# A change to a kernel

A Trainium2 kernel in raw Bass. Each change is traced through the code before it is run; then its result is given, and at the end why.

## The inputs

From the reference program:

~~~python
D_MODEL = 2048
BATCH = 1
SEQ = 512
DEPTH = 2
GRID_W = 64
CTX_LEN = 256
HEAD_DIM = 128
HALF_DIM = HEAD_DIM // 2
AXIS_FREQS = HEAD_DIM // 4
ROPE_THETA = 10000.0
N_HEADS_A = 8
N_KV_A = 2
N_HEADS_B = 8
N_KV_B = 2
G_A = N_HEADS_A // N_KV_A
G_B = N_HEADS_B // N_KV_B
Q_BLOCK = 128
WINDOW = 128
BAND = Q_BLOCK + 2 * WINDOW
ATTN_SCALE = HEAD_DIM ** -0.5
NEG_INF = -1e30
Q_W = (N_HEADS_A + N_HEADS_B) * HEAD_DIM
KV_A_W = N_KV_A * HEAD_DIM
KV_B_W = N_KV_B * HEAD_DIM
KV_W = 2 * KV_A_W + 2 * KV_B_W
ATTN_WIDTH = Q_W
EVEN_IN = Q_W + KV_W + ATTN_WIDTH
POOL_WIDTH = D_MODEL
POOL_SIZES = (2, 4, 8, 16)
N_POOL_GROUPS = len(POOL_SIZES)
POOL_GROUP = POOL_WIDTH // N_POOL_GROUPS
ODD_IN = 2 * POOL_WIDTH
EPS = 1e-6
N_EVEN = (DEPTH + 1) // 2
N_ODD = DEPTH // 2
DEPTH_2 = 1
SB_HEADS = D_MODEL // (2 * HEAD_DIM)
RET_HEADS = D_MODEL // (2 * HEAD_DIM)
SB_WIDTH = SB_HEADS * HEAD_DIM
RET_WIDTH = RET_HEADS * HEAD_DIM
MIX_WIDTH = SB_WIDTH + RET_WIDTH
RET_CHUNK = 128
def setup_inputs(seed=0):
    out = dict(first_inputs(seed))
    for name, value in second_inputs(seed + 1).items():
        if name != "x":
            out[name + "_2"] = value
    return out
def setup_inputs(seed=0):
    import zlib
    import numpy as np
    out = dict(_drawn_inputs(seed))
    spreads = {}
    factors = {'ev_pre_g': 2.772,
     'ev_post_g': 3.002,
     'ev_q_norm': 8.0,
     'ev_k_norm': 8.0,
     'ev_sink': 8.0,
     'od_post_g': 3.659,
     'norm_gain_2': 4.48,
     'sb_q_gain_2': 8.0,
     'sb_k_gain_2': 8.0,
     'ret_norm_gain_2': 8.0}
    for name, (base, spread) in spreads.items():
        noise = np.random.default_rng([zlib.crc32(name.encode()), seed]).standard_normal(out[name].shape)
        drawn = base * np.exp(spread * noise) if base else spread * noise
        out[name] = __import__('jax').numpy.asarray(drawn.astype(out[name].dtype))
    for name, factor in factors.items():
        out[name] = (out[name] * factor).astype(out[name].dtype)
    return out
~~~

## The kernel

This version passes the check below. Parts that the changes do not touch are left out, as marked.

~~~python
from contextlib import ExitStack
import concourse.bass as bass
from concourse import mybir
F32 = mybir.dt.float32
F32R = mybir.dt.float32r
ALU = mybir.AluOpType
ACT = mybir.ActivationFunctionType
AX_X = mybir.AxisListType.X
P = 128
D = 2048
KT = 16
SEQ = 512
CTX = 256
EPS = 1e-6
# ... lines 15 to 31 left out
    def up(self, *keys, by=1):
        self.n += by
        for k in keys:
            self.value[k] = self.n
        return self.sem, by
class Count:
    def then_inc(self, sem, by):
        return self
# ... lines 40 to 46 left out
    def wait_ge(self, sig, key):
        if self.real:
            v = sig.value[key]
            if v > self.past.get(sig.sem.name, 0):
                self.o.wait_ge(sig.sem, v)
                self.past[sig.sem.name] = v
# ... lines 53 to 55 left out
def build(nc, ctx, T, out):
# ... lines 57 to 61 left out
    def place(name, shape, dt, at=None):
# ... lines 63 to 71 left out
    HLO, _ = place("HLO", [P, KT, SEQ], F32R)
    Y, y0 = place("Y", [P, KT, SEQ], F32)
    CT, _ = place("CT", [P, KT, CTX], F32, y0)
    CLO, _ = place("CLO", [P, KT, CTX], F32R, y0)
    CHI, _ = place("CHI", [P, KT, CTX], F32R, y0 + 4 * KT * CTX)
    XN = [place(f"XN{i}", [P, D], F32, h0 + 4 * i * D)[0] for i in range(6)]
    LATE = [place(f"LATE{i}", [P, 4, 256], F32, h0 + 4 * SEQ * (KT + 8 + 2 * i))[0] for i in range(4)]
    NR, NS = 3, 3
# ... lines 80 to 85 left out
    SQ2 = [place(f"SQ{i}", [P, SEQ], F32)[0] for i in range(2)]
    TM, _ = place("TM", [P, SEQ], F32)
    TY, _ = place("TY", [P, SEQ], F32)
    TT_, _ = place("TT", [P, SEQ], F32)
    DUMP, _ = place("DUMP", [P, D], F32, d0)
    RB, _ = place("RB", [P, 6, P], F32, d0 - 2048)
    IDN, _ = place("IDN", [P, P], F32)
    ONE, _ = place("ONE", [P, P], F32)
    CS, _ = place("CS", [P, SEQ], F32)
    SN, _ = place("SN", [P, SEQ], F32)
    MK, _ = place("MK", [P, 3, P], F32)
    COL, _ = place("COL", [P, 304], F32)
    MOD, _ = place("MOD", [P, 3, 48], F32)
    MODX, _ = place("MODX", [P, 32], F32)
    SC, _ = place("SC", [P, 48], F32)
    SM, _ = place("SM", [P, 64], F32)
    s0 = top[0]
    room = end - 32 - s0
    def scratch(name, shape, dt, off):
        size = 4
        for s in shape[1:]:
            size *= s
        assert off + size <= room, (name, off, size, room)
        return place(name, shape, dt, s0 + off)[0]
    K1 = 1024
# ... lines 111 to 114 left out
    PT = scratch("PT", [P, 6, SEQ], F32, 30 * K1)
    QR = scratch("QR", [P, 2, SEQ], F32, 42 * K1)
    MORE = [scratch(f"MORE{i}", [P, 4, 256], F32, 32 * K1 + i * 4 * K1) for i in range(2)]
# ... lines 118 to 124 stand in the diff
    PLO = scratch("PLO", [P, 4, SEQ], F32R, 26112 + 8192)
    RC = scratch("RC", [P, SEQ], F32, 26112 + 16384)
    Q2 = [scratch(f"Q2{i}", [P, 2, SEQ], F32, i * 4 * K1) for i in range(2)]
# ... lines 128 to 134 left out
    WB = [scratch(f"WB{i}", [P, SEQ], F32, 38 * K1 + i * 2 * K1) for i in range(2)]
    TA = [scratch(f"TA{i}", [P, SEQ], F32, 42 * K1 + i * 2 * K1) for i in range(2)]
    TRIR = scratch("TRIR", [P, P], F32R, 46 * K1)
# ... lines 138 to 143 stand in the diff
    G = [[bank("G0"), bank("G1")], [bank("G2"), bank("G3")]]
    S = bank("S", 1024)
    TB = bank("TB")
    OB = bank("OB")
# ... lines 148 to 151 left out
    par, sel, cst, rope, tri, spill, rcd, dkd = map(sig, ("par", "sel", "cst", "rope", "tri", "spill", "rc", "dk"))
    xnd = [sig(f"xn{i}") for i in range(6)]
    back = [sig(f"back{i}") for i in range(4)]
    outd = [sig(f"out{i}") for i in range(4)]
    sigs = raw + mraw + [par, sel, cst, rope, tri, spill, rcd, dkd] + xnd + back + outd
    def on_chip(*names):
        made = [sig(n) for n in names]
        sigs.extend(made)
        return made
    p_col, p_xt, p_stat, p_row, p_cols, p_gemm, p_red, p_score, p_turn, p_pv = on_chip(
        "p_col", "p_xt", "p_stat", "p_row", "p_cols", "p_gemm", "p_red", "p_score", "p_turn", "p_pv")
    p_z, p_cum, p_sv, p_out = on_chip("p_z", "p_cum", "p_sv", "p_out")
    a_intro, a_whi, a_xt, a_sq, a_rs, a_row, a_h, a_ev, a_exp, a_turn, a_silu, a_sqy = on_chip(
        "a_intro", "a_whi", "a_xt", "a_sq", "a_rs", "a_row", "a_h", "a_ev", "a_exp", "a_turn", "a_silu", "a_sqy")
    a_ph, a_st, a_out, a_sum = on_chip("a_ph", "a_st", "a_out", "a_sum")
# ... lines 167 to 174 stand in the diff
    def f(t):
        return t.bitcast(F32)
    def weight(w, n0, nk=KT, k0=0):
        return [w[(k0 + c) * P:(k0 + c + 4) * P, n0:n0 + 256].rearrange("(t p) n -> p t n", p=P)
                for c in range(0, nk, 4)]
    def out_units(w):
        a, b = weight(w, 0), weight(w, 256)
        return [a[:3] + b[:3] + a[3:] + b[3:]] + [weight(w, 256 * i) for i in range(2, 8)]
# ... lines 183 to 202 stand in the diff
    chunks = [c for u in units for c in u]
    first_chunk = [0]
    for u in units:
# ... lines 206 to 217 left out
    mod_jobs = ([("ev", T["ev_mod_w"][0], nb, 0, 0, 160) for nb in range(16, 24)]
                + [("od", T["od_mod_w"][0], nb, 1, 0, 208) for nb in range(24)]
# ... lines 220 to 226 stand in the diff
        return h >= 8
    def kv_of(h):
        return h // 4 if h < 8 else 2 + (h - 8) // 4
    def score_jobs(h, qt):
# ... lines 231 to 234 left out
        lo = 512 - n * P
# ... lines 236 to 238 left out
    def make_plan():
        todo = []
        background = []
        gates = [[], []]
        at = {"load": 0, "split": 0, "use": 0, "unit": 0, "pair": 0}
# ... lines 244 to 246 left out
        def put(*stage):
            todo.append(stage)
# ... lines 249 to 252 left out
        def split_next():
            put("split", at["split"])
            at["split"] += 1
            load_next()
        def step(gens):
            for g in list(gens):
                if next(g, False) is False and g in background:
                    background.remove(g)
        def finish(g):
            if g in background:
                for _ in g:
                    pass
                background.remove(g)
# ... lines 266 to 272 stand in the diff
            at["pair"] += n // 8 + 1
            for c in range(n):
                i = at["use"]
                at["use"] += 1
                while at["split"] <= i:
                    split_next()
# ... lines 279 to 287 stand in the diff
                for nt in range(2):
# ... lines 289 to 295 stand in the diff
            def work(u, i, c, last):
                uu, k0 = TWO[c]
                pair = (first + uu) % 2
                if c == 3:
                    gated(pair)
                if c == 6:
# ... lines 302 to 308 stand in the diff
            def work(u, i, c, last):
                for t in range(tiles):
# ... lines 311 to 339 left out
        mods = mod_stream()
# ... lines 341 to 406 left out
        for nt in range(2):
# ... lines 408 to 410 left out
        task = chain([norm_rope(("k", 0), True), norm_rope(("kc", 0), True),
                      norm_rope(("k", 1), True), norm_rope(("kc", 1), True)])
        background.append(task)
        u, pair = gemm("hc", 1)
        finish(task)
        for nt in range(2):
            put("k_copy", 1, nt, pair, u)
        task = chain([norm_rope(("k", 2), False), norm_rope(("k", 3), False)])
        background.append(task)
        pair = at["pair"] % 2
# ... lines 421 to 472 left out
        task = None
        for p in range(8):
# ... lines 475 to 481 left out
            task = pair_task(p)
            background.append(task)
        h_unit = u
        def project_out(layer, h_unit):
# ... lines 486 to 492 left out
            for k in range(12):
                put("y_split", layer, k, h_unit)
            u, first = gemm_two(layer, tail)
# ... lines 496 to 524 stand in the diff
                yield
        need_mods(7)
# ... lines 527 to 533 stand in the diff
            yield
            yield
# ... lines 536 to 547 left out
        def pool_product(g):
            mix_last[g] = at["unit"] + 1
            for uu in range(2):
                u, pair = gemm("p", g)
                for nt in range(2):
                    gated(0)
                    gated(1)
# ... lines 555 to 567 stand in the diff
            for uu in range(2):
                u, pair = gemm("h", 2)
                silu(2, 4 * g + 2 * uu, pair, u)
        h_unit = u
        finish(task)
        pool_product(3)
        need_mods(8 + 23)
# ... lines 575 to 581 stand in the diff
            while events:
                for stage in events.pop(t, []):
# ... lines 584 to 612 left out
        def ret_task(n):
# ... lines 614 to 632 left out
                events.setdefault(t + 15, []).append(("rt_norm", h))
            for _ in timed(events):
# ... lines 635 to 644 stand in the diff
            for i in range(2):
                put("v3_copy", n, i, pair, u)
            if task is not None:
                finish(task)
            task = sb_task(n) if n < 4 else ret_task(n)
# ... lines 650 to 652 left out
        h_unit = u
        need_mods(8 + 24 + 23)
        project_out(3, h_unit)
        for _ in write_out(3):
# ... lines 657 to 661 left out
        what, n = key
# ... lines 663 to 679 left out
    def operand(kind, layer, k):
        if kind == "p":
            return PHI[:, k, :], PLO[:, k, :], (v_pool, (layer, "lo", 3))
        if kind == "y":
            return HHI[:, k, :], HLO[:, k, :], (v_ysp, (layer, k))
        return HHI[:, k, :], HLO[:, k, :], ((v_h, ("x", k)) if layer == 1 else (v_tile, (layer, k)))
# ... lines 686 to 688 left out
        lo, hi, cur, sh = 1, 544, 1, 1
        for _ in range(level):
# ... lines 691 to 721 left out
    def pool_program(e):
        def add(o, a, b):
            return e.o.tensor_tensor(o, a, b, ADD)
        def scratch_free(layer):
            if layer == 1:
                e.wait_ge(p_pv, 15)
            elif layer == 2:
                e.wait_ge(p_gemm, ("mix", 3))
                e.wait_ge(v_pool, (3, "lo", 3))
            else:
                e.wait_ge(p_sv, (15, "end"))
                e.wait_ge(v_gate, (3, 15))
# ... lines 734 to 737 left out
        for stage, *a in plan:
            if stage == "x_spill":
                q, i = a
                e.wait_ge(p_row, i)
                if q == 0:
                    e.wait_ge(a_xt, (5, 3))
                    e.wait_ge(v_xt, (5, 2))
                e.o.dma_start(XS.ap()[:, 4 * q:4 * q + 4, :], XR[:, 4 * q:4 * q + 4, :]).then_inc(
                    *spill.up((1, q), *([1] if q == 3 else []), by=16))
            elif stage == "x_back":
                layer, q = a
                scratch_free(layer)
# ... lines 750 to 765 stand in the diff
                    e.wait_ge(v_ux, (layer, k, 1))
# ... lines 767 to 786 stand in the diff
            elif stage == "pool_level":
                g, level = a
                cur, nxt, lo, hi, sh = level_of(g, level)
                if level:
                    e.wait_ge(g_pool, (g, level - 1))
                else:
                    e.wait_ge(v_pool, (g, "pairs"))
# ... lines 794 to 822 left out
    def act_program(e):
        sq = [None, None]
        chain = None
        ls = [None, None]
        cum = None
        def af(o, i, fn, bias=0.0, scale=1.0):
            return e.o.activation(o, i, fn, bias=bias, scale=scale)
        def cp(o, i, scale=1.0):
            return e.o.activation(o, i, ACT.Copy, scale=scale)
        def rstd(key, stat, n, bank, count):
            e.wait_ge(p_stat, stat)
            e.wait_ge(v_intro, "eps")
            if chain:
                e.wait_ge(*chain)
            af(TY[:, 0:n], bank, ACT.Ln, SM[:, 50:51], 1.0 / count).then_inc(*a_rs.up((key, 1)))
            e.wait_ge(a_rs, (key, 1))
            af(TY[:, 0:n], TY[:, 0:n], ACT.Exp, 0.0, -0.5).then_inc(*a_rs.up((key, 2)))
# ... lines 840 to 852 left out
        for stage, *a in plan:
# ... lines 854 to 975 left out
            elif stage == "silu_b":
                layer, k, pair, nt, u = a
                e.wait_ge(v_silu, (layer, k, "log"))
                af(SQ2[0][:, :], SQ2[0][:, :], ACT.Exp).then_inc(*a_silu.up((layer, k, 4)))
            elif stage == "y_split":
                layer, k, hu = a
                e.wait_ge(v_gate, (layer, k))
                e.wait_ge(p_gemm, (hu, 1))
                cp(HHI[:, k, :], Y[:, k, :]).then_inc(*a_h.up(("y", layer, k)))
            elif stage == "o_copy":
# ... lines 986 to 1018 stand in the diff
                    e.wait_ge(v_tile, (layer, k, "scaled"))
                    e.wait_ge(p_gemm, (hu, 1))
# ... lines 1021 to 1030 stand in the diff
                cp(UP[0][:, j, 16:528], G[pair][nt][:, :]).then_inc(*a_ev.up(("u", g, j)))
            elif stage == "pool_split":
                g, j = a
                e.wait_ge(v_pool, (g, "mean"))
                if g:
                    e.wait_ge(p_gemm, ("mix", g - 1))
                cp(PHI[:, j, :], UP[pooled_in(g)][:, j, 16:528]).then_inc(*a_ph.up((g, j)))
            elif stage == "tables3":
                e.wait_ge(tri, "sb")
                cp(TRIR[:, :], MK[:, 0, :]).then_inc(*a_intro.up("tri"))
# ... lines 1041 to 1048 stand in the diff
                    *a_ev.up((what + "3", 2 * n + nt)))
            elif stage == "v3_copy":
                n, i, pair, u = a
                e.wait_ge(p_gemm, (u, 1))
                if n >= 2:
                    e.wait_ge(p_sv, (2 * n - 3, "end"))
                cp(V2[n % 2][:, 2 * i:2 * i + 2, :], G[pair][i][:, :].rearrange("p (t n) -> p t n", t=2)).then_inc(
                    *a_ev.up(("v3", n, i)))
            elif stage == "turn3":
                (what, h), half = a
                chain = v_nr, ((what + "3", h), "end" if half else "cross")
# ... lines 1060 to 1112 left out
    def dve_program(e):
        sq = [None, None]
        turned = None
        def tt(o, a, b, op):
            return e.o.tensor_tensor(o, a, b, op)
        def ts(o, a, s1, s2, op0, op1=None):
            return e.o.tensor_scalar(o, a, s1, s2, op0, op1) if op1 else e.o.tensor_scalar(o, a, s1, None, op0)
        def stt(o, a, s, b, op0, op1):
            return e.o.scalar_tensor_tensor(out=o, in0=a, scalar=s, in1=b, op0=op0, op1=op1)
        def rstd(key, n, bank, count):
            t, y = TT_[:, 0:n], TY[:, 0:n]
            e.wait_ge(a_rs, (key, 1))
            ts(TM[:, 0:n], bank, 1.0 / count, EPS, MUL, ADD).then_inc(*v_rs.up((key, 1)))
            e.wait_ge(a_rs, (key, 2))
            tt(t, y, y, MUL).then_inc(*v_rs.up((key, 2)))
            e.wait_ge(v_rs, (key, 2))
            stt(t, t, -0.5, TM[:, 0:n], MUL, MUL).then_inc(*v_rs.up((key, 3)))
            e.wait_ge(v_rs, (key, 3))
            stt(y, t, 1.5, y, ADD, MUL).then_inc(*v_rs.up((key, 4)))
# ... lines 1132 to 1145 left out
        for stage, *a in plan:
# ... lines 1147 to 1154 left out
            elif stage == "x_rstd":
                m, y, t, r = RS[:, 12:18], RS[:, 6:12], RS[:, 18:24], RS[:, 24:30]
                e.wait_ge(a_sum, 5)
                ts(m, RS[:, 0:6], 1.0 / D, EPS, MUL, ADD).then_inc(*v_rs.up(("in", 1)))
                e.wait_ge(a_rs, ("in", 2))
                tt(t, y, y, MUL).then_inc(*v_rs.up(("in", 2)))
                e.wait_ge(v_rs, ("in", 2))
                stt(t, t, -0.5, m, MUL, MUL).then_inc(*v_rs.up(("in", 3)))
# ... lines 1163 to 1168 stand in the diff
                e.wait_ge(p_xt, "cast")
                e.o.tensor_copy(TY[:, :], TB[:, :]).then_inc(*v_xt.up("cast"))
            elif stage == "row_cols":
# ... lines 1172 to 1335 left out
            elif stage == "y_split":
                layer, k, hu = a
                e.wait_ge(a_h, ("y", layer, k))
                tt(HLO[:, k, :], Y[:, k, :], f(HHI[:, k, :]), SUB).then_inc(*v_ysp.up((layer, k)))
            elif stage == "o_copy":
                layer, k, pair, nt, u, done = a
                if layer == 3:
                    e.wait_ge(p_gemm, done)
                    e.wait_ge(v_mod, 55)
                    e.wait_ge(v_ysp, (3, 15))
# ... lines 1346 to 1384 stand in the diff
                    e.wait_ge(a_h, ("t", layer, j))
                    stt(HLO[:, j, :], SQ2[j % 2][:, :], MOD[:, layer - 1, j:j + 1], f(HHI[:, j, :]), ADD,
                        SUB).then_inc(*v_tile.up((layer, j)))
                    sq[j % 2] = v_tile, (layer, j)
            elif stage == "pool_first":
                g, = a
                e.wait_ge(a_ev, ("u", g, 3))
# ... lines 1392 to 1499 left out
            elif stage == "x_out":
                q, i = a
                if i % 2:
# ... lines 1503 to 1507 left out
                    e.o.tensor_copy(XO[i][:, :], OB[:, :]).then_inc(*v_out.up((q, i)))
    def pe_program(e):
        tb, ob = (v_intro, "sink"), None
        gf = [[None, None], [None, None]]
        sf = [None, None]
        def mm(o, l, r, start, stop):
# ... lines 1514 to 1519 stand in the diff
            return mm(o, wl, hi, False, stop)
        e.wait_ge(cst, "cst")
# ... lines 1522 to 1526 left out
        for stage, *a in plan:
# ... lines 1528 to 1604 left out
            elif stage == "mm":
# ... lines 1606 to 1609 left out
                for j in (2 * jj, 2 * jj + 1):
# ... lines 1611 to 1616 left out
                    if kind == "hc":
                        e.wait_ge(v_h, ("c", k))
                        if k == 0 and nt == 0:
                            e.wait_ge(*ob)
                        t = split_mm(OB[:, nt * CTX:(nt + 1) * CTX], wh[:, j, cols], wl[:, j, cols], CHI[:, k, :],
                                     CLO[:, k, :], k == 0 and nt == 0, last and j == 3)
                    if j == 3 and (nt or last):
                        named = ([i] if nt else []) + ([(u, nt)] if last else [])
                        if kind == "p" and nt and u == mix_last[layer]:
# ... lines 1626 to 1638 stand in the diff
                    t = split_mm(G[pair][nt][:, :], wh[:, j, cols], wl[:, j, cols], hi, lo, k == 0, k == 15)
                    if k == 15 or nt and j == 3:
                        t.then_inc(*p_gemm.up(*([i] if nt and j == 3 else []),
                                              *([(u, "two", uu, nt)] if k == 15 else [])))
            elif stage == "mt":
# ... lines 1644 to 1648 left out
                for j in range(4):
                    k = 4 * c + j
                    if t_ < 4:
                        cols = slice(t_ * P, t_ * P + P)
                        hi, lo = HHI[:, k, cols], HLO[:, k, cols]
                        ready, key = operand("h", layer, k)[2]
                    else:
                        cols = slice((t_ - 4) * P, (t_ - 4) * P + P)
                        hi, lo = CHI[:, k, cols], CLO[:, k, cols]
# ... lines 1658 to 1710 left out
            elif stage == "turn":
# ... lines 1712 to 1719 left out
                if part:
                    ob = a_turn, (h, qt, part)
                else:
                    tb = a_turn, (h, qt, part)
# ... lines 1724 to 1733 left out
            elif stage == "gate":
                ob = v_gate, (1, a[0])
            elif stage == "silu_b":
                layer, k, pair, nt, u = a
                gf[pair][nt] = v_silu, (layer, k)
            elif stage == "o_copy":
# ... lines 1740 to 1775 stand in the diff
                gf[pair][i] = a_ev, ("v3", n, i)
            elif stage in ("st_z", "rt_z"):
                h, kt = a
                c0, b, i = kt * P, h // 2 % 2, h % 2
                e.wait_ge(*sf[kt % 2])
# ... lines 1781 to 1861 left out
    sq = np.stack([np.eye(P), np.ones((P, P))]).astype(f4)
# ... lines 1863 to 1905 left out
~~~

## The check

Each version is built for the chip and then run in the instruction-level simulator with its race detector on. The run must end, and the outputs must be finite and agree with the reference within bounds. A version can fail by a data race, a semaphore race, a deadlock, NaN or inf, wrong values, a read of memory that it has not written, or a refusal by the build. The simulator fills memory that was never written with NaN and refuses most reads of bytes that still belong to an earlier tile.

## Change 1, to the kernel above

~~~diff
--- before.py
+++ after.py
@@ -118,7 +118,9 @@
     ROW = [scratch(f"ROW{i}", [P, 256], F32, 40 * K1 + i * K1) for i in range(2)]
     RS = scratch("RS", [P, 32], F32, 44 * K1)
     SC32 = scratch("SC32", [P, KT, 32], F32, 42 * K1)
-    SACC = scratch("SACC", [P, SEQ], F32, 44 * K1)
+    YSQ = [scratch(f"YSQ{i}", [P, SEQ], F32, 32 * K1 + i * 2 * K1) for i in range(2)]
+    XY = [scratch(f"XY{i}", [P, SEQ], F32, 36 * K1 + i * 2 * K1) for i in range(2)]
+    SUMS = [scratch(f"SUM{i}", [P, SEQ], F32, 40 * K1 + i * 2 * K1) for i in range(3)]
     XR = scratch("XR", [P, KT, SEQ], F32, 0)
     UP = [scratch(f"UP{i}", [P, 4, 544], F32, i * 8704) for i in range(3)]
     PHI = scratch("PHI", [P, 4, SEQ], F32R, 26112)
@@ -138,6 +140,8 @@
     ONER = scratch("ONER", [P, P], F32R, 46 * K1 + 512)
     XO = [scratch(f"XO{i}", [P, SEQ], F32, 32 * K1 + i * 2 * K1) for i in range(4)]
     LS2 = [LS, LSB]
+    SQ4 = SQ2 + [TM, TT_]
+    ROOT1, ROOT2, NORM2 = COL[:, 12:16], COL[:, 32:36], COL[:, 36:40]
     OFF = {3: 0, 2: 128, 1: 384, 0: 768}
     def bank(name, n=512):
         return ctx.enter_context(nc.psum_tensor(name, [P, n], F32))
@@ -167,8 +171,8 @@
     v_intro, v_wlo, v_xt, v_rs, v_xn, v_cols, v_h, v_acc, v_mod, v_nr, v_sm, v_gate, v_silu = on_chip(
         "v_intro", "v_wlo", "v_xt", "v_rs", "v_xn", "v_cols", "v_h", "v_acc", "v_mod", "v_nr", "v_sm", "v_gate",
         "v_silu")
-    v_ysp, v_ux, v_tile, v_pool, v_res, v_st, v_out = on_chip(
-        "v_ysp", "v_ux", "v_tile", "v_pool", "v_res", "v_st", "v_out")
+    v_ysp, v_ux, v_tile, v_pool, v_res, v_st, v_out, v_xy = on_chip(
+        "v_ysp", "v_ux", "v_tile", "v_pool", "v_res", "v_st", "v_out", "v_xy")
     g_sum, g_ux, g_pad, g_pool = on_chip("g_sum", "g_ux", "g_pad", "g_pool")
     XS = nc.dram_tensor("x_spill", [P, KT, SEQ], F32)
     MUL, ADD, SUB, MAX, MIN = ALU.mult, ALU.add, ALU.subtract, ALU.max, ALU.min
@@ -183,20 +187,26 @@
     def pool_units(g):
         return [weight(T["od_pool_w"][0, g], 0, 4), weight(T["od_pool_w"][0, g], 256, 4)]
     ev_w, od_w, w2 = T["ev_w_in"][0], T["od_w_in"][0], T["w_in_2"][0]
-    first_k, first_v = weight(ev_w, 2048), weight(ev_w, 2304)
-    units = [[c for kv in zip(first_k, first_v) for c in kv], weight(ev_w, 2560), weight(ev_w, 2816)]
+    def both(w, n0, n1):
+        return [c for two in zip(weight(w, n0), weight(w, n1)) for c in two]
+    units = [both(ev_w, 2048, 2304), weight(ev_w, 2560), weight(ev_w, 2816)]
     for p in range(8):
         units += [weight(ev_w, 3072 + 256 * p), weight(ev_w, 256 * p)]
     units += out_units(T["ev_w_out"][0])
     for g in range(4):
-        units += [weight(od_w, 512 * g), weight(od_w, 512 * g + 256)]
-        if g:
+        if g == 0:
+            units += [both(od_w, 0, 256)]
+        else:
+            units += [weight(od_w, 512 * g), weight(od_w, 512 * g + 256)]
             units += pool_units(g - 1)
         units += [weight(od_w, 2048 + 512 * g), weight(od_w, 2048 + 512 * g + 256)]
     units += pool_units(3)
     units += out_units(T["od_w_out"][0])
     for p in range(4):
-        units += [weight(w2, 1024 * i + 256 * p) for i in range(4)]
+        if p == 0:
+            units += [both(w2, 0, 1024), weight(w2, 2048), weight(w2, 3072)]
+        else:
+            units += [weight(w2, 1024 * i + 256 * p) for i in range(4)]
     for p in range(4):
         units += [weight(w2, 4096 + 1024 * i + 256 * p) for i in range(4)]
     units += out_units(T["w_out_2"][0])
@@ -220,7 +230,7 @@
                 + [("w2", T["w_ada_2"][0], nb, 2, 32, 256) for nb in range(24)])
     TWO = [(0, 0), (0, 4), (0, 8), (1, 0), (1, 4), (1, 8), (0, 12), (1, 12)]
     def added_by_pool(k):
-        return (k % 8 in (0, 2, 4, 6, 7) or k % 4 == 1) and k < 14
+        return k > 1
     def x_done(layer, k):
         return (g_ux, (layer, k)) if added_by_pool(k) else (v_ux, (layer, k, 2))
     def banded(h):
@@ -266,7 +276,7 @@
         def gated(pair):
             while gates[pair]:
                 finish(gates[pair].pop())
-        def unit(work):
+        def unit(work, quiet=False):
             u = at["unit"]
             at["unit"] += 1
             n = len(units[u])
@@ -279,9 +289,10 @@
                 work(u, i, c, c == n - 1)
                 while at["split"] < min(i + NS, len(chunks)):
                     split_next()
-                step([mods])
+                if not (quiet and c >= n - 2):
+                    step([mods])
             return u
-        def gemm(kind, layer):
+        def gemm(kind, layer, quiet=False):
             pair = at["pair"] % 2
             gated(pair)
             def work(u, i, c, last):
@@ -289,7 +300,28 @@
                     for jj in range(2):
                         put("mm", kind, layer, u, i, c, nt, jj, pair, last)
                         step(background)
-            return unit(work), pair
+            return unit(work, quiet), pair
+        def gemm_dual(layer, tiles):
+            first = at["pair"] % 2
+            gated(0)
+            gated(1)
+            u = at["unit"]
+            at["unit"] += 1
+            at["pair"] += 2
+            for c in range(8):
+                i = at["use"]
+                at["use"] += 1
+                while at["split"] <= i:
+                    split_next()
+                for jj in range(2):
+                    for nt in range(2):
+                        put("mm2", "h", layer, u, i, c % 2, c // 2 * 4, nt, jj, (first + c) % 2)
+                    next(tiles, None)
+                while at["split"] < min(i + NS, len(chunks)):
+                    split_next()
+            for _ in tiles:
+                pass
+            return u, first
         def gemm_two(layer, tail):
             first = at["pair"] % 2
             gated(first)
@@ -302,7 +334,7 @@
                     tail()
                 for nt in range(2):
                     for jj in range(2):
-                        put("mm2", layer, u, i, uu, k0, nt, jj, pair)
+                        put("mm2", "y", layer, u, i, uu, k0, nt, jj, pair)
                         step(background)
             return unit(work), first
         def gemm_tok(layer, tiles, pair):
@@ -496,29 +528,47 @@
             for uu in range(2):
                 for nt in range(2):
                     put("o_copy", layer, 2 * uu + nt, (first + uu) % 2, nt, u, (u, "two", uu, nt))
+            more = products(layer, range(4), 3)
             for uu in range(2, 8):
-                if layer == 3 and uu % 2 == 0:
-                    background.append(write_out(uu // 2 - 1))
-                u, pair = gemm("y", layer)
+                if layer == 3:
+                    if uu % 2 == 0:
+                        background.append(write_out(uu // 2 - 1))
+                else:
+                    background.append(more)
+                u, pair = gemm("y", layer, uu == 7 and layer < 3)
+                finish(more)
                 for nt in range(2):
-                    put("o_copy", layer, 2 * uu + nt, pair, nt, u, (u, nt))
-            if layer < 3:
-                put("o_rstd", layer)
+                    k = 2 * uu + nt
+                    put("o_copy", layer, k, pair, nt, u, (u, nt))
+                    if layer < 3 and k >= 14:
+                        put("o_more", layer, k)
+                more = products(layer, (2 * uu, 2 * uu + 1), 3)
             return u
+        def products(layer, tiles, apart):
+            for k in tiles:
+                for _ in range(apart):
+                    yield
+                put("o_more", layer, k)
+                if k == 13:
+                    for _ in range(7):
+                        yield
+                    put("o_sums", layer)
         def next_layer(layer, h_unit):
-            for k in range(0, KT, 2):
-                for k2 in ([0, 1, 2, 3] if k == 0 else [k + 2, k + 3] if k + 2 < KT else []):
-                    put("x_add", layer - 1, k2)
-                put("x_square", layer, k)
-            put("x_keep", layer)
-            put("h_rstd", layer)
-            def rest():
-                for k in range(5, KT + 1):
+            put("o_rstd", layer - 1)
+            put("n_rstd", layer)
+            put("x_add", layer - 1, 0)
+            put("x_add", layer - 1, 1)
+            put("x_add", layer - 1, 2)
+            def tiles():
+                for k in range(KT + 1):
+                    if k + 3 < KT:
+                        put("x_add", layer - 1, k + 3)
+                        if k % 4 == 0:
+                            put("x_keep", layer, k // 4)
                     put("tile", layer, k, h_unit)
-                    yield
-            for k in range(5):
-                put("tile", layer, k, h_unit)
-            background.append(rest())
+                    if k > 3:
+                        yield
+            return gemm_dual(layer, tiles())
         def write_out(q):
             for i in range(4):
                 put("x_out", q, i)
@@ -527,7 +577,7 @@
         put("gate_gain", 1)
         h_unit = project_out(1, h_unit)
         need_mods(8 + 15)
-        next_layer(2, h_unit)
+        first_unit = next_layer(2, h_unit)
         put("pads")
         def pool_group(g):
             put("pool_first", g)
@@ -555,13 +605,17 @@
                     put("mix_gate", g, 2 * uu + nt, pair, nt, u)
         task = None
         for g in range(4):
-            for uu in range(2):
-                u, pair = gemm("h", 2)
-                if task is not None:
+            if g == 0:
+                u, first = first_unit
+                for uu in range(2):
+                    for nt in range(2):
+                        put("u_copy", 0, 2 * uu + nt, (first + uu) % 2, nt, (u, "two", uu, nt))
+            else:
+                for uu in range(2):
+                    u, pair = gemm("h", 2)
                     finish(task)
-                for nt in range(2):
-                    put("u_copy", g, 2 * uu + nt, pair, nt, u)
-            if g:
+                    for nt in range(2):
+                        put("u_copy", g, 2 * uu + nt, pair, nt, (u, nt))
                 pool_product(g - 1)
             task = pool_group(g)
             background.append(task)
@@ -575,7 +629,7 @@
         put("gate_gain", 2)
         h_unit = project_out(2, h_unit)
         need_mods(8 + 24 + 15)
-        next_layer(3, h_unit)
+        first_unit = next_layer(3, h_unit)
         put("tables3")
         def timed(events):
             t = 0
@@ -635,10 +689,15 @@
                 yield
         task = None
         for n in range(8):
-            for what in "qk":
-                u, pair = gemm("h", 3)
-                for nt in range(2):
-                    put("qk_copy", what, n, nt, pair, u)
+            for x, what in enumerate("qk"):
+                if n == 0:
+                    u, first = first_unit
+                    for nt in range(2):
+                        put("qk_copy", what, n, nt, (first + x) % 2, (u, "two", x, nt))
+                else:
+                    u, pair = gemm("h", 3)
+                    for nt in range(2):
+                        put("qk_copy", what, n, nt, pair, (u, nt))
             pair = at["pair"] % 2
             gated(pair)
             u = gemm_tok(3, 4, pair)
@@ -750,16 +809,20 @@
                 e.wait_ge(spill, layer)
                 e.o.dma_start(XR[:, 4 * q:4 * q + 4, :], XS.ap()[:, 4 * q:4 * q + 4, :]).then_inc(
                     *back[q].up(layer, by=16))
-            elif stage == "o_copy":
-                layer, k, pair, nt, u, done = a
-                if layer < 3 and k < 14:
-                    e.wait_ge(a_sqy, (layer, k))
-                    if k == 0:
-                        scratch_free(layer)
-                        e.o.tensor_copy(SACC[:, :], SQ2[0][:, :]).then_inc(*g_sum.up((layer, k)))
-                    else:
-                        e.wait_ge(g_sum, (layer, k - 1))
-                        add(SACC[:, :], SACC[:, :], SQ2[nt][:, :]).then_inc(*g_sum.up((layer, k)))
+            elif stage == "o_more":
+                layer, k = a
+                if 0 < k < 14:
+                    scratch_free(layer)
+                    for x, (name, ready, key) in enumerate((("y", a_sqy, (layer, k)), ("b", v_xy, (layer, k)),
+                                                            ("c", a_sq, ("e", layer, k)))):
+                        tile = (SQ4[k % 4], XY[k % 2], YSQ[k % 2])[x]
+                        e.wait_ge(ready, key)
+                        if k == 1:
+                            old = (SQ4[0], XY[0], YSQ[0])[x]
+                        else:
+                            old = SUMS[x]
+                            e.wait_ge(g_sum, (layer, k - 1, name))
+                        add(SUMS[x][:, :], old[:, :], tile[:, :]).then_inc(*g_sum.up((layer, k, name)))
             elif stage == "x_add":
                 layer, k = a
                 if added_by_pool(k):
@@ -767,20 +830,21 @@
                     e.wait_ge(back[k // 4], layer)
                     add(Y[:, k, :], Y[:, k, :], XR[:, k, :]).then_inc(*g_ux.up((layer, k)))
             elif stage == "x_keep":
-                layer, = a
-                e.wait_ge(g_ux, (layer - 1, 13))
-                e.wait_ge(v_ux, (layer - 1, 15, 2))
-                for q in range(4):
-                    e.wait_ge(back[q], layer - 1)
-                e.o.dma_start(XS.ap(), Y[:, :, :]).then_inc(*spill.up(layer, by=16))
+                layer, q = a
+                e.wait_ge(g_ux, (layer - 1, 4 * q + 3))
+                if q == 0:
+                    e.wait_ge(v_ux, (layer - 1, 1, 2))
+                e.wait_ge(back[q], layer - 1)
+                e.o.dma_start(XS.ap()[:, 4 * q:4 * q + 4, :], Y[:, 4 * q:4 * q + 4, :]).then_inc(
+                    *spill.up((layer, q), *([layer] if q == 3 else []), by=16))
             elif stage == "pads":
-                e.wait_ge(g_ux, (1, 13))
-                e.wait_ge(v_ux, (1, 15, 2))
+                e.wait_ge(g_ux, (1, 15))
+                e.wait_ge(v_ux, (1, 1, 2))
                 for i in range(3):
                     e.o.memset(UP[i][:, :, :], 0.0).then_inc(*g_pad.up(i))
             elif stage == "pool_first":
                 g, = a
-                e.wait_ge(v_ux, (1, 15, 2))
+                e.wait_ge(g_ux, (1, 15))
                 if g:
                     e.wait_ge(v_pool, (g - 1, "rc"))
                 e.o.dma_start(RC[:, :], T["t_rcnt"][g]).then_inc(*rcd.up(g, by=16))
@@ -986,33 +1050,49 @@
                 layer, k, pair, nt, u, done = a
                 if layer < 3:
                     e.wait_ge(p_gemm, done)
-                    e.wait_ge(*sq[nt])
-                    af(SQ2[nt][:, :], G[pair][nt][:, :], ACT.Square).then_inc(*a_sqy.up((layer, k)))
-                    sq[nt] = (g_sum, (layer, k)) if k < 14 else (p_stat, ("o", layer, k))
+                    if k >= 4:
+                        e.wait_ge(g_sum, (layer, max(k - 4, 1), "y"))
+                    elif k < 2:
+                        e.wait_ge(*sq[k])
+                    else:
+                        e.wait_ge(v_ysp, (layer, 15))
+                    af(SQ4[k % 4][:, :], G[pair][nt][:, :], ACT.Square).then_inc(*a_sqy.up((layer, k)))
+                    if k % 4 < 2:
+                        sq[k % 4] = g_sum, (layer, max(k, 1), "y")
                     e.wait_ge(v_ysp, (layer, 15))
                     e.wait_ge(v_intro, ("gate", layer))
                     cp(Y[:, k, :], G[pair][nt][:, :], MOD[:, layer - 1, 32 + k:33 + k]).then_inc(
                         *a_ev.up(("o", layer, k)))
+            elif stage == "o_more":
+                layer, k = a
+                e.wait_ge(a_ev, ("o", layer, k))
+                if k >= 2:
+                    e.wait_ge(g_sum, (layer, max(k - 2, 1), "c"))
+                elif layer == 1:
+                    e.wait_ge(p_pv, 15)
+                else:
+                    e.wait_ge(p_gemm, ("mix", 3))
+                    e.wait_ge(v_pool, (3, "lo", 3))
+                af(YSQ[k % 2][:, :], Y[:, k, :], ACT.Square).then_inc(*a_sq.up(("e", layer, k)))
             elif stage == "o_rstd":
                 layer, = a
-                rstd(("o", layer), ("o", layer, 15), SEQ, OB[:, :], D)
-            elif stage == "x_square":
-                layer, k = a
-                for x in range(2):
-                    t = ((SQ2[0], SQ2[1]), (TM, TT_))[k // 2 % 2][x]
-                    e.wait_ge(*x_done(layer - 1, k + x))
-                    if k >= 4:
-                        e.wait_ge(p_stat, ("n", layer, k - 4))
-                    elif k == 2:
-                        e.wait_ge(v_rs, (("o", layer - 1), 4))
-                    else:
-                        e.wait_ge(*sq[x])
-                    af(t[:, :], Y[:, k + x, :], ACT.Square).then_inc(*a_sq.up(("n", layer, k + x)))
-                sq[:] = [(p_stat, ("n", layer, k))] * 2
-                chain = p_stat, ("n", layer, k)
-            elif stage == "h_rstd":
+                e.wait_ge(v_rs, (("o", layer), 1))
+                af(COL[:, 4:8], COL[:, 0:4], ACT.Ln).then_inc(*a_rs.up((("o", layer), 1)))
+                e.wait_ge(a_rs, (("o", layer), 1))
+                af(COL[:, 4:8], COL[:, 4:8], ACT.Exp, 0.0, -0.5).then_inc(*a_rs.up((("o", layer), 2)))
+                e.wait_ge(p_xt, ("r1", layer))
+                if chain:
+                    e.wait_ge(*chain)
+                cp(TY[:, :], TB[:, :]).then_inc(*a_xt.up(("r1", layer)))
+            elif stage == "n_rstd":
                 layer, = a
-                rstd(("n", layer), ("n", layer, 14), SEQ, OB[:, :], D)
+                e.wait_ge(v_rs, (("n", layer), "sum"))
+                af(COL[:, 24:28], NORM2, ACT.Ln, SM[:, 50:51], 1.0 / D).then_inc(*a_rs.up((("n", layer), 1)))
+                e.wait_ge(a_rs, (("n", layer), 1))
+                af(COL[:, 24:28], COL[:, 24:28], ACT.Exp, 0.0, -0.5).then_inc(*a_rs.up((("n", layer), 2)))
+                e.wait_ge(p_xt, ("r2", layer))
+                cp(TT_[:, :], S[:, 0:512]).then_inc(*a_xt.up(("r2", layer)))
+                chain = v_ux, (layer - 1, 15, 1)
             elif stage == "tile":
                 layer, k, hu = a
                 if k < KT:
@@ -1021,10 +1101,9 @@
                     e.o.activation(HHI[:, k, :], SQ2[k % 2][:, :], ACT.Identity,
                                    bias=MOD[:, layer - 1, k:k + 1]).then_inc(*a_h.up(("t", layer, k)))
                     sq[k % 2] = v_tile, (layer, k)
-                chain = v_tile, (layer, k - 1 if k else 0)
             elif stage == "u_copy":
-                g, j, pair, nt, u = a
-                e.wait_ge(p_gemm, (u, nt))
+                g, j, pair, nt, done = a
+                e.wait_ge(p_gemm, done)
                 e.wait_ge(g_pad, 2)
                 if g:
                     e.wait_ge(v_pool, (g - 1, "lo", 3))
@@ -1041,8 +1120,8 @@
                 e.wait_ge(*x_done(2, 15))
                 cp(ONER[:, :], ONE[:, :]).then_inc(*a_intro.up("one"))
             elif stage == "qk_copy":
-                what, n, nt, pair, u = a
-                e.wait_ge(p_gemm, (u, nt))
+                what, n, nt, pair, done = a
+                e.wait_ge(p_gemm, done)
                 if n >= 2:
                     e.wait_ge(p_sv, (2 * n - 3, "end"))
                 cp((Q2 if what == "q" else K2)[n % 2][:, nt, :], G[pair][nt][:, :]).then_inc(
@@ -1163,6 +1242,8 @@
                 e.wait_ge(v_rs, ("in", 3))
                 stt(r, t, 1.5, y, ADD, MUL).then_inc(*v_rs.up(("in", 4)))
                 e.wait_ge(v_rs, ("in", 4))
+                e.wait_ge(v_intro, "sc")
+                e.o.tensor_copy(NORM2, RS[:, 2:6]).then_inc(*v_rs.up(("in", "kept")))
                 for n in range(6):
                     ts(RB[:, n, :], ONE[:, :], RS[:, 24 + n:25 + n], None, MUL).then_inc(*v_xn.up(n))
             elif stage == "x_cast":
@@ -1346,39 +1427,75 @@
                     e.wait_ge(back[k // 4], 3)
                     stt(Y[:, k, :], G[pair][nt][:, :], MOD[:, 2, 32 + k:33 + k], XR[:, k, :], MUL, ADD).then_inc(
                         *v_res.up(k))
+                elif k % 4 < 2:
+                    sq[k % 4] = g_sum, (layer, max(k, 1), "y")
+            elif stage == "o_more":
+                layer, k = a
+                e.wait_ge(a_ev, ("o", layer, k))
+                e.wait_ge(back[k // 4], layer)
+                if k >= 2:
+                    e.wait_ge(g_sum, (layer, max(k - 2, 1), "b"))
+                elif layer == 1:
+                    e.wait_ge(p_pv, 15)
+                else:
+                    e.wait_ge(p_gemm, ("mix", 3))
+                    e.wait_ge(v_pool, (3, "lo", 3))
+                tt(XY[k % 2][:, :], Y[:, k, :], XR[:, k, :], MUL).then_inc(*v_xy.up((layer, k)))
             elif stage == "o_rstd":
                 layer, = a
-                rstd(("o", layer), SEQ, OB[:, :], D)
+                m, y, t = COL[:, 0:4], COL[:, 4:8], COL[:, 8:12]
+                e.wait_ge(p_stat, ("o", layer, 15))
+                ts(m, OB[:, 0:4], 1.0 / D, EPS, MUL, ADD).then_inc(*v_rs.up((("o", layer), 1)))
+                e.wait_ge(a_rs, (("o", layer), 2))
+                tt(t, y, y, MUL).then_inc(*v_rs.up((("o", layer), 2)))
+                e.wait_ge(v_rs, (("o", layer), 2))
+                stt(t, t, -0.5, m, MUL, MUL).then_inc(*v_rs.up((("o", layer), 3)))
+                e.wait_ge(v_rs, (("o", layer), 3))
+                stt(ROOT1, t, 1.5, y, ADD, MUL).then_inc(*v_rs.up((("o", layer), 4)))
+            elif stage == "n_rstd":
+                layer, = a
+                m, y, t = COL[:, 20:24], COL[:, 24:28], COL[:, 28:32]
+                e.wait_ge(p_stat, ("m", layer))
+                e.wait_ge(v_rs, (("o", layer - 1), 4))
+                tt(t, S[:, 520:524], ROOT1, MUL).then_inc(*v_rs.up((("n", layer), "yy")))
+                e.wait_ge(v_rs, (("n", layer), "yy"))
+                stt(t, S[:, 516:520], 2.0, t, MUL, ADD).then_inc(*v_rs.up((("n", layer), "xy")))
+                e.wait_ge(v_rs, (("n", layer), "xy"))
+                tt(t, t, ROOT1, MUL).then_inc(*v_rs.up((("n", layer), "added")))
+                e.wait_ge(v_rs, (("n", layer), "added"))
+                tt(NORM2, NORM2, t, ADD).then_inc(*v_rs.up((("n", layer), "total")))
+                e.wait_ge(v_rs, (("n", layer), "total"))
+                ts(NORM2, NORM2, 0.0, None, MAX).then_inc(*v_rs.up((("n", layer), "sum")))
+                e.wait_ge(v_rs, (("n", layer), "sum"))
+                ts(m, NORM2, 1.0 / D, EPS, MUL, ADD).then_inc(*v_rs.up((("n", layer), 1)))
+                e.wait_ge(a_rs, (("n", layer), 2))
+                tt(t, y, y, MUL).then_inc(*v_rs.up((("n", layer), 2)))
+                e.wait_ge(v_rs, (("n", layer), 2))
+                stt(t, t, -0.5, m, MUL, MUL).then_inc(*v_rs.up((("n", layer), 3)))
+                e.wait_ge(v_rs, (("n", layer), 3))
+                stt(ROOT2, t, 1.5, y, ADD, MUL).then_inc(*v_rs.up((("n", layer), 4)))
+                e.wait_ge(v_mod, (23, 47)[layer - 2])
+                g = MOD[:, layer - 1, 16:32]
+                gain = COL[:, 80:96] if layer == 2 else COL[:, 112:128]
+                stt(g, g, 1.0, gain, ADD, MUL).then_inc(*v_intro.up(("gain", layer)))
             elif stage == "x_add":
                 layer, k = a
-                e.wait_ge(v_rs, (("o", layer), 4))
-                e.wait_ge(a_ev, ("o", layer, k))
+                e.wait_ge(a_xt, ("r1", layer))
+                e.wait_ge(a_sq, ("e", layer, k))
+                e.wait_ge(v_xy, (layer, k))
                 tt(Y[:, k, :], Y[:, k, :], TY[:, :], MUL).then_inc(*v_ux.up((layer, k, 1)))
                 if not added_by_pool(k):
                     e.wait_ge(v_ux, (layer, k, 1))
                     e.wait_ge(back[k // 4], layer)
                     tt(Y[:, k, :], Y[:, k, :], XR[:, k, :], ADD).then_inc(*v_ux.up((layer, k, 2)))
-            elif stage == "x_square":
-                layer, k = a
-                if k:
-                    t, t2 = ((SQ2[0], SQ2[1]), (TM, TT_))[k // 2 % 2]
-                    e.wait_ge(a_sq, ("n", layer, k + 1))
-                    tt(t[:, :], t[:, :], t2[:, :], ADD).then_inc(*v_ux.up(("n", layer, k)))
-                sq[:] = [(p_stat, ("n", layer, k))] * 2
-            elif stage == "h_rstd":
-                layer, = a
-                rstd(("n", layer), SEQ, OB[:, :], D)
-                e.wait_ge(v_mod, (23, 47)[layer - 2])
-                g = MOD[:, layer - 1, 16:32]
-                gain = COL[:, 80:96] if layer == 2 else COL[:, 112:128]
-                stt(g, g, 1.0, gain, ADD, MUL).then_inc(*v_intro.up(("gain", layer)))
             elif stage == "tile":
                 layer, k, hu = a
                 if k < KT:
-                    e.wait_ge(v_rs, (("n", layer), 4))
+                    e.wait_ge(a_xt, ("r2", layer))
                     e.wait_ge(v_intro, ("gain", layer))
                     e.wait_ge(*sq[k % 2])
-                    stt(SQ2[k % 2][:, :], Y[:, k, :], MOD[:, layer - 1, 16 + k:17 + k], TY[:, :], MUL,
+                    e.wait_ge(*x_done(layer - 1, k))
+                    stt(SQ2[k % 2][:, :], Y[:, k, :], MOD[:, layer - 1, 16 + k:17 + k], TT_[:, :], MUL,
                         MUL).then_inc(*v_tile.up((layer, k, "scaled")))
                 if k > 0:
                     j = k - 1
@@ -1514,6 +1631,11 @@
             return e.o.matmul(o, l, r, start=start, stop=stop, skip_group_check=True)
         def tr(o, i):
             return e.o.transpose(o, i, IDN[:, :])
+        def token_sums(x, tile, start):
+            for n in range(4):
+                o = OB[:, n:n + 1] if x == 0 else S[:, 512 + 4 * x + n:513 + 4 * x + n]
+                t = mm(o, tile[:, n * P:(n + 1) * P], ONE[:, 0:1], start and n == 0, True)
+            return t
         def split_mm(o, wh, wl, hi, lo, start, stop):
             mm(o, wh, hi, start, False)
             mm(o, wh, lo, False, False)
@@ -1626,13 +1748,13 @@
                             named.append(("mix", layer))
                         t.then_inc(*p_gemm.up(*named))
             elif stage == "mm2":
-                layer, u, i, uu, k0, nt, jj, pair = a
+                kind, layer, u, i, uu, k0, nt, jj, pair = a
                 wh, wl = WHI[i % NS], WLO[i % NS]
                 cols = slice(nt * P, nt * P + P)
                 e.wait_ge(v_wlo, i)
                 for j in (2 * jj, 2 * jj + 1):
                     k = k0 + j
-                    hi, lo, (ready, key) = operand("y", layer, k)
+                    hi, lo, (ready, key) = operand(kind, layer, k)
                     e.wait_ge(ready, key)
                     if k == 0:
                         e.wait_ge(*gf[pair][nt])
@@ -1740,36 +1862,47 @@
                 layer, k, pair, nt, u, done = a
                 gf[pair][nt] = (a_ev, ("o", layer, k)) if layer < 3 else (v_res, k)
                 if layer < 3 and k >= 14:
-                    if k == 14:
-                        e.wait_ge(g_sum, (layer, 13))
-                        e.wait_ge(*ob)
-                        mm(OB[:, :], ONE[:, :], SACC[:, :], True, False)
                     e.wait_ge(a_sqy, (layer, k))
-                    mm(OB[:, :], ONE[:, :], SQ2[nt][:, :], False, k == 15).then_inc(*p_stat.up(("o", layer, k)))
+                    token_sums(0, SQ4[k % 4], False).then_inc(*p_stat.up(("o", layer, k)))
+            elif stage == "o_sums":
+                layer, = a
+                e.wait_ge(*ob)
+                e.wait_ge(*sf[1])
+                for x, name in enumerate("ybc"):
+                    e.wait_ge(g_sum, (layer, 13, name))
+                    token_sums(x, SUMS[x], x < 2)
+            elif stage == "o_more":
+                layer, k = a
+                if k >= 14:
+                    e.wait_ge(v_xy, (layer, k))
+                    token_sums(1, XY[k % 2], False)
+                    e.wait_ge(a_sq, ("e", layer, k))
+                    token_sums(2, YSQ[k % 2], False).then_inc(*p_stat.up(*([("m", layer + 1)] if k == 15 else [])))
             elif stage == "o_rstd":
-                ob = v_rs, (("o", a[0]), 1)
-            elif stage == "x_square":
-                layer, k = a
-                t, t2 = ((SQ2[0], SQ2[1]), (TM, TT_))[k // 2 % 2]
-                if k == 0:
-                    e.wait_ge(a_sq, ("n", layer, 0))
-                    e.wait_ge(*ob)
-                    mm(OB[:, :], ONE[:, :], t[:, :], True, False)
-                    e.wait_ge(a_sq, ("n", layer, 1))
-                    mm(OB[:, :], ONE[:, :], t2[:, :], False, False).then_inc(*p_stat.up(("n", layer, k)))
-                else:
-                    e.wait_ge(v_ux, ("n", layer, k))
-                    mm(OB[:, :], ONE[:, :], t[:, :], False, k == 14).then_inc(*p_stat.up(("n", layer, k)))
-            elif stage == "h_rstd":
-                ob = v_rs, (("n", a[0]), 1)
+                layer, = a
+                e.wait_ge(v_rs, (("o", layer), 4))
+                e.wait_ge(*tb)
+                for n in range(4):
+                    t = tr(TB[:, n * P:(n + 1) * P], ROOT1[:, n:n + 1].to_broadcast([P, P]))
+                t.then_inc(*p_xt.up(("r1", layer)))
+                tb = a_xt, ("r1", layer)
+                ob = v_rs, (("o", layer), 4)
+            elif stage == "n_rstd":
+                layer, = a
+                e.wait_ge(v_rs, (("n", layer), 4))
+                e.wait_ge(*sf[0])
+                for n in range(4):
+                    t = tr(S[:, n * P:(n + 1) * P], ROOT2[:, n:n + 1].to_broadcast([P, P]))
+                t.then_inc(*p_xt.up(("r2", layer)))
+                sf = [(a_xt, ("r2", layer)), (v_rs, (("n", layer), "xy"))]
             elif stage == "u_copy":
-                g, j, pair, nt, u = a
+                g, j, pair, nt, done = a
                 gf[pair][nt] = a_ev, ("u", g, j)
             elif stage == "mix_gate":
                 g, j, pair, nt, u = a
                 gf[pair][nt] = v_gate, (2, 4 * g + j)
             elif stage == "qk_copy":
-                what, n, nt, pair, u = a
+                what, n, nt, pair, done = a
                 gf[pair][nt] = a_ev, (what + "3", 2 * n + nt)
             elif stage == "v3_copy":
                 n, i, pair, u = a
~~~

### Trace

1. The hunks, in order.
- Scratch: SACC goes; YSQ (32K–36K), XY (36K–40K) and SUMS (40K–46K) come.
- Names: SQ4 = SQ2 + [TM, TT_]; ROOT1, ROOT2 and NORM2 in COL 12:16, 32:36, 36:40; new semaphore v_xy.
- Units: `both` interleaves the first two units of layers 2 and 3. `added_by_pool` becomes k > 1.
- Plan: `quiet`, `gemm_dual`, `mm2` with a kind, `products`, a new `next_layer`; `u_copy` and `qk_copy` take a `done` key.
- Pool: three running sums, x_keep in four DMAs, changed waits for pads and pool_first.
- ACT: squares into SQ4 and YSQ, o_rstd, n_rstd.
- DVE: XY products, small [P,4] roots, x_add, tile reading TT_.
- PE: token sums in OB 0:4 and S 516:524, broadcast transposes to TB and S 0:512.

2. Space. SUMS[2] ends at 44K+2K = 46K, where TRIR starts. ONER already ends at 47K, so `room` holds. XR is 0–32K and YSQ starts at 32K, so the reloaded x is not touched.

3. Do the new tiles hit live data? In layer 1, PT is 30K–42K and QR 42K–46K. ACT and DVE wait `p_pv, 15` at k=0, and Pool calls `scratch_free`. In layer 2, PHI is 26112–34304, PLO to 42496 and RC to 44544. The waits are `("mix", 3)` and `(3, "lo", 3)`. Later, the RC DMA lands over SUMS after `g_ux (1,15)`. That rests on `v_ux`, then `a_xt r1`, then `p_xt r1`, which PE issues after reading SUMS. Ordered.

4. SQ4 rotation. k=0,1 wait the old `sq`. k=2,3 wait `v_ysp (layer,15)` before writing TM and TT_. k=4 waits `g_sum(1,"y")`, and that add read both SQ4[0] and SQ4[1]. k=6 waits sum 2; k=14 waits sum 10; k=15 waits 11. SQ4[2] and SQ4[3] hold tiles 14 and 15 for PE, while tiles 12 and 13 sit in SQ2. DVE tile 0 then overwrites SQ2[0] after `g_sum(12,"y")`, tile 1 after 13. Closed. Whether left-out background work uses TM in this phase is not visible.

5. YSQ and XY rotation. k=2 and k=3 wait `g_sum(1, ...)`, which consumed both starting slots. k=14 waits sum 12, k=15 waits 13. Pool adds at k=1 read slot 0 and slot 1; waiting for key 1 implies key 0 on the same counter. Each later add waits its own `g_sum (k-1, name)`.

6. Placement of `products`. In uu=2, four tiles take 12 yields of 16 steps. In uu=7, o_more 12 falls on step 4, o_more 13 on step 7 and o_sums on step 14. `finish(more)` would force it anyway, before o_copy 14. `quiet` stops mods after c=2 and c=3, so mods cannot come between o_sums and the last o_copy. o_copy 14, o_more 14, o_copy 15 and o_more 15 follow.

7. Can need_mods clobber the open sums? `o_rstd` now follows `need_mods(8 + 15)`, and `ob` is not updated at o_sums. If that call still emitted mod stages writing OB or S, sums would be lost. The mod stages and stream are left out. Layer 1 has 4+4+64+32 = 104 chunk steps after its first unit, less 2. If a job took about four steps, 24 jobs would be done in 96. Layer 2 adds 104−8−2 = 94, giving 196 against 48 jobs × 4 = 192. Nothing printed shows a fault; some risk stays.

8. PSUM bits. OB: `start and n == 0` clears the bank bits, and columns 1–3 then overwrite. S second bank: x=1 starts at column 516, clearing the bank; x=2 has start False and overwrites 520:524 because the bits are clear. Later token sums use start False and add. This agrees with the Trainium skill's PSUM page: the first matmul clears the whole bank's bits, and others overwrite where clear. The two open groups lie in disjoint columns, the idiom it allows.

9. Reads of those sums. DVE reads OB after `p_stat ("o",15)`, while PE goes on in S, another bank. DVE reads S 516:524 after `("m", layer)`, incremented by the last matmul of o_more 15. PE transposes into S 0:512, another bank, after `sf[0]`. Each DVE op has one PSUM input.

10. Arithmetic. Token sums give out[token] = sum over channels, as lhsT is the 128-token slice. The new norm is x² + r(2·xy + r·yy): lines "yy", "xy", "added", "total" give exactly that. ROOT1 multiplies twice. Columns `RS[:, 2:6]` must be the four x tiles. XN has six tiles, and the spill of x waits on tile 5, which fits context first; the definition is left out. NORM2 is carried on for layer 3.

11. Broadcast transpose. out[i, j] = ROOT1[j, n], so every partition holds the token row. The input is SBUF fp32 with step 0 in the free dimension; partitions come from dim 0. TB is 512 wide, filled by four transposes. ACT copies to TY and TT_ after `p_xt`. TY waits `chain`; TT_'s last PE reader precedes `p_xt r2`.

12. COL cells. The NORM2 copy waits `v_intro "sc"`. SC is 48 wide, so COL 0:48 being its raw source fits, though the load is left out. Rewrites in layer 2 follow the layer 1 readers through v_rs, a_rs and a_xt.

13. gemm_dual. Chunk c uses weight c%2 and k0 = c//2·4, matching `both`. Key i is incremented at jj=1, nt=1; the "two" keys at k=15 for c=6,7. Split of chunk i+2 needs chunk i−1 free. After chunk c, tile stages reach 2c+5, so v_tile reaches 2c+4. c=1 needs 3 of 6, c=3 needs 7 of 10, c=7 needs 15 and all are out. No cycle. `pair` advances 2 as n//8+1 did.

14. x_add and x_keep. Quarter q is put after x_add 4q+3: k=0, 4, 8, 12. It waits `g_ux (4q+3)`, and q=0 also `v_ux (1,2)`. Spill key `layer` is the total of all four DMAs, so a wait needs every increment. pads wait both the last Pool read and DVE's k=1 read of XR. Tile k waits `x_done`.

15. Is x_back put before o_more? Pool's o_more needs v_xy, and that needs `back`. The printed stretch after gemm_two holds no x_back, so it lies in the left-out head or the tail, both earlier. Pool does not block itself.

16. Layer 3's Q2 over XR: qk_copy waits the "two" key, whose matmuls wait v_tile 15, behind g_ux 15. Closed.

17. No fault follows from the printed lines. The riskiest new access is the pair of sum groups in OB and S, left open until o_rstd and n_rstd. The start pattern, the `quiet` window and the p_stat waits close it, apart from the unseen mod stages. The forecast is a pass.

Verdict before the run: it passes the check (chance of passing: 77 in 100).

### Result

The version passed the check.

## Why change 1 passed

A near version failed with a data race:

~~~text
PsumBankConflict: PSUM bank conflict (core 0): Activation READ(OB) and the earlier DVE READ(OB) both use PSUM bank 7, partitions 0-31, and nothing orders them: the earlier instruction is DVE instruction #1221 and engine Activation is only synchronized with DVE instructions through #1219.
Prior Instruction I-7728 : DVE TensorScalarPtr wait:S[s_p_stat]>=15 out=[dt.float32@COL_90_set:[[304, 128], [1, 4]]] in=[dt.float32@OB_set:[[512, 128], [1, 4]], 0.00048828125, 0.000001] op0=AluOpType.mult reverse0=False op1=AluOpType.add reverse1=False apply_transpose=False is_tensor_scalar_addr=False is_scalar_tensor_tensor=False is_tensor_tensor_scan=False negate_second_output=False  update:S[s_v_rs]++1
[cut]
~~~

From that version to this one:

~~~diff
--- before.py
+++ after.py
@@ -1077,6 +1077,6 @@
             elif stage == "o_rstd":
                 layer, = a
-                e.wait_ge(p_stat, ("o", layer, 15))
-                af(COL[:, 4:8], OB[:, 0:4], ACT.Ln, SM[:, 50:51], 1.0 / D).then_inc(*a_rs.up((("o", layer), 1)))
+                e.wait_ge(v_rs, (("o", layer), 1))
+                af(COL[:, 4:8], COL[:, 0:4], ACT.Ln).then_inc(*a_rs.up((("o", layer), 1)))
                 e.wait_ge(a_rs, (("o", layer), 1))
                 af(COL[:, 4:8], COL[:, 4:8], ACT.Exp, 0.0, -0.5).then_inc(*a_rs.up((("o", layer), 2)))
~~~

The easiest place to break is the small root over the token sums in `OB`. DVE reads them after `e.wait_ge(p_stat, ("o", layer, 15))` with `ts(m, OB[:, 0:4], 1.0 / D, EPS, MUL, ADD)`. In the near version ACT waited on the same `p_stat` key and ran `Ln` straight from `OB[:, 0:4]`. Nothing ordered it against that DVE read.

The message names exactly this pair: `Activation READ(OB)` against DVE instruction #1221, the mult/add that waits on `s_p_stat` at 15, with ACT synchronized with DVE only through #1219.

Here ACT has `e.wait_ge(v_rs, (("o", layer), 1))` and reads `COL[:, 0:4]`, the SBUF result of that DVE instruction. DVE is then the only reader of these sums in `OB`, and the copy is complete before ACT starts. `EPS` is already in it, so `Ln` needs no bias. `n_rstd` has the same shape: only DVE reads `S[:, 516:524]`, and ACT takes `NORM2` from SBUF after the `"sum"` key.

The deciding rule is that two engines may not touch one PSUM bank and quadrant unordered, even with two reads. The message states it for partitions 0-31, and the Trainium skill's PSUM page says the same, ScalarE-read with VectorE-read included.

On a chip. No chip run of this version is shown, and a pass in the simulator leaves that open.

The trace in hindsight. The forecast was right. Steps 8 and 9 carried it: the start pattern of the two sum groups, and DVE reading `OB` while PE works in another bank. Step 9 listed only DVE and PE. It never asked whether ACT also reads `OB` in `o_rstd`, the access that broke the near version, so that risk stayed unclosed. The recounted figures hold, among them 104 and 94 chunk steps, `o_sums` at step 14, and 2c+4 for `v_tile`. Step 7's four steps per job was a guess, and steps 4, 10, 12 and 15 leaned in part on left-out lines. The pass settles those doubts for the simulator only.

To carry over. When a change moves a PSUM result into a short chain shared by ACT and DVE, list every engine that reads that bank, and check that two reads released by the same semaphore key are ordered, or that only one engine reads PSUM and the other takes the SBUF copy.
